# Hybrid attention and recurrence layer with a routed top-8 expert mixture

A Trainium2 kernel in raw Bass, and a series of changes to it. Each change is traced through the code, then its result is given.

After the attention, recurrence and routing stages, an expert loop runs 64 blocks per pass, one block of up to 128 gathered tokens per expert, unrolled by `RING` = 4. The sync engine loads expert weights into four ring slots, the gpsimd queue gathers token rows into `xg` and scatters weighted rows from `y_sb` to `y_dram`, and the tensor engine transposes the tokens and runs the gate, up and down projections. The scalar engine copies `bank[5]` and the vector engine copies `bank[6]` into one of two `y_sb` buffers, scaled by `slot_gate`. Counting semaphores order all of this: `y_mm` counts finished blocks (starting at `RING - 1`), `y_ready` counts copies into `y_sb` (two per block), and `scattered` and `gathered` count DMA completions by block parity. When the scatters are done, `picked` is loaded from `y_dram` and summed per token.

## The inputs

The reference program's inputs, by name, type and shape:

~~~text
x_prompt: float32 [1, 128, 1024]
x_sample: float32 [1, 256, 1024]
cache_k: float32 [1, 1, 128, 8, 64]
cache_v: float32 [1, 1, 128, 8, 64]
state_h_fwd: float32 [1, 1, 512]
state_h_bwd: float32 [1, 1, 512]
c: float32 [1, 1024]
c_ctx: float32 [1024]
norm1_g: float32 [1, 1024]
norm2_g: float32 [1, 1024]
final_g: float32 [1024]
w_ada: float32 [1, 1024, 6144]
b_ada: float32 [1, 6144]
w_in: float32 [1, 1024, 4608]
rpb: float32 [1, 8, 15, 31]
conv_w: float32 [1, 4, 512]
conv_b: float32 [1, 512]
rg_wa: float32 [1, 2, 8, 64, 64]
rg_ba: float32 [1, 2, 512]
rg_wx: float32 [1, 2, 8, 64, 64]
rg_bx: float32 [1, 2, 512]
rg_lam: float32 [1, 2, 512]
w_pa: float32 [1, 512, 1024]
w_pb: float32 [1, 512, 1024]
w_out: float32 [1, 1024, 1024]
w_router: float32 [1, 1024, 64]
b_router: float32 [1, 64]
w_gate_e: float32 [1, 64, 1024, 256]
w_up_e: float32 [1, 64, 1024, 256]
w_down_e: float32 [1, 64, 256, 1024]
w_gate_s: float32 [1, 1024, 256]
w_up_s: float32 [1, 1024, 256]
w_down_s: float32 [1, 256, 1024]
~~~

## The kernel

This version passes the check below. Parts that the changes do not touch are left out, as marked.

~~~python
from contextlib import ExitStack
import concourse.bass as bass
from concourse import mybir
F32 = mybir.dt.float32
BF16 = mybir.dt.bfloat16
I32 = mybir.dt.int32
ALU = mybir.AluOpType
ACT = mybir.ActivationFunctionType
AX = mybir.AxisListType.X
P = 128
D = 1024
KD = D // P
NCTX, NLAT = 128, 256
NTOK = NCTX + NLAT
TT = NTOK // P
H, DH = 8, 64
DATT = H * DH
GW = 64
KH, KW = 8, 16
DRNN = 512
CT = DRNN // P
NE, TOPK, NG = 64, 8, 8
GE = NE // NG
FE = 256
EPS = 1e-6
RG_C = 8.0
SCALED = 2.5
BIG = 1e30
CAP = P
MAXPASS = NTOK // CAP
RING = 4
NBLK = NE * MAXPASS
RC = 387
LAT0 = 131
NTAB = NBLK + 3
NVEC = 52
LOWEST = -3.0e38
NSTEP = 24
def hybrid_step(nc, x_prompt, x_sample, cache_k, cache_v, state_f, state_b, c, c_ctx,
# ... lines 40 to 44 left out
    with ctx:
        KB = 1024
        arena = ctx.enter_context(nc.sbuf_tensor("arena", [P, 207 * 256 + 160], F32))
        base = 16512
        def at(name, shape, kb, dt=F32):
            return nc.alloc_sbuf_tensor_at(name, shape, dt, offset=int(base + kb * KB))
        def sem(name):
            return ctx.enter_context(nc.semaphore(name))
        bank = [ctx.enter_context(nc.psum_tensor(f"bank{i}", [P, 512], F32)) for i in range(8)]
# ... lines 54 to 59 left out
        def little(name, shape, dt=F32, size=4):
            n = 1
            for s in shape[1:]:
                n *= s
            t = at(name, shape, place[0], dt)
            place[0] += ((n * size + 31) // 32 * 32) / KB
            assert place[0] <= limit[0], name
            return t
# ... lines 68 to 96 left out
        npass_i = little("npass_i", [P, 1], I32)
        slot_val = little("slot_val", [P, RING])
        slot_row = little("slot_row", [P, RING], I32)
        slot_tok = little("slot_tok", [P, RING], I32)
        slot_gate = little("slot_gate", [P, RING])
        EX = 44
        SLOTS = 3
# ... lines 104 to 136 left out
        ring_at = [72, 48, 24, 0]
        ring_w = [at(f"ring_w{i}", [P, 2, KD, FE], EX + ring_at[i]) for i in range(RING)]
        ring_d = [at(f"ring_d{i}", [P, 2, D], EX + ring_at[i] + 16) for i in range(RING)]
        xg = [at(f"xg{i}", [P, D], EX + 96 + 4 * i) for i in range(2)]
        hs_t = at("hs_t", [P, 2, NTOK], EX + 104)
        hs_g = at("hs_g", [P, 2, NTOK], EX + 107)
        h2_row = at("h2_row", [P, TT, D], EX + 112)
        xg_t = [at(f"xg_t{i}", [P, KD, CAP], EX + 104 + 4 * i) for i in range(2)]
        y_sb = [at(f"y_sb{i}", [P, D], EX + 112 + 4 * i) for i in range(2)]
        act_sb = at("act_sb", [P, 2, FE], EX + 120)
        silu_sb = at("silu_sb", [P, 2, FE], EX + 122)
# ... lines 148 to 181 left out
        rpb_dram = nc.dram_tensor("rpb_dram", (7 * H, GW * P), F32, kind="Internal").ap()
        h2_dram = nc.dram_tensor("h2_dram", (NTOK, D), F32, kind="Internal").ap()
        y_dram = nc.dram_tensor("y_dram", (NTOK * TOPK, D), F32, kind="Internal").ap()
# ... lines 185 to 196 left out
        S = {n: sem(n) for n in """x_loaded cond_loaded vec_loaded cache_loaded bias_loaded block_loaded
# ... lines 198 to 208 left out
            dve_step pool_turn sp_turn num_step onehot_ready idx_mm idx_ready xgt_mm xgt_evac gu_mm silu_done act_ready
            at_mm at_evac y_mm y_ready x2_ready y_done out_stored""".split()}
        stream_ready = [sem(f"stream_ready{i}") for i in range(SLOTS)]
        gathered = [sem(f"gathered{i}") for i in range(2)]
        scattered = [sem(f"scattered{i}") for i in range(2)]
        picked_loaded = [sem(f"picked_loaded{i}") for i in range(TT)]
        ring_ready = [sem(f"ring_ready{i}") for i in range(RING)]
        block = ctx.enter_context(nc.Block())
        def link(eng, s):
            count = [0]
            def go(ins):
                count[0] += 1
                ins.then_inc(s, 1)
                eng.wait_ge(s, count[0])
            return go
        def unit(s):
            return (s, 0) if s < H else ((s - H) // 2, 1 + (s - H) % 2)
        def half_rows(h):
            return slice(DH * (h % 2), DH * (h % 2) + DH)
        def out_rows(t):
            return y_prompt[0] if t == 0 else y_sample[0, (t - 1) * P:t * P, :]
        @block.sync
        def _(sp):
            def stream_item(n):
                kind, i = items[n]
                slot, ready = stream[n % SLOTS], stream_ready[n % SLOTS]
                if n >= SLOTS:
                    sp.wait_ge(S[used[n - SLOTS][0]], used[n - SLOTS][1])
                cols = slice(i * 512, (i + 1) * 512)
                as_k = {"pa": 4, "pb": 4}.get(kind, KD)
                dst = slot[:, :].rearrange("p (k n) -> p k n", k=as_k)
                if kind == "ada":
                    sp.dma_start(dst, w_ada[0].rearrange("(p k) n -> p k n", k=KD)[:, :, cols]).then_inc(ready, 16)
                    if i >= 2:
                        sp.wait_ge(S["ada_row"], i - 1)
                    sp.dma_start(b_row[:, i % 2, :], b_ada[0:1, cols].to_broadcast([2, 512])).then_inc(ready, 16)
                elif kind == "in":
                    sp.dma_start(dst, w_in[0].rearrange("(p k) n -> p k n", k=KD)[:, :, cols]).then_inc(ready, 16)
                elif kind in ("pa", "pb"):
                    w = w_pa if kind == "pa" else w_pb
                    sp.dma_start(dst, w[0].rearrange("(k p) n -> p k n", p=P)).then_inc(ready, 16)
                elif kind == "out":
                    sp.dma_start(dst, w_out[0].rearrange("(k p) n -> p k n", p=P)[:, :, cols]).then_inc(ready, 16)
                elif kind == "sgu":
                    sp.dma_start(slot[:, 0:2048], w_gate_s[0].rearrange("(p k) n -> p (k n)", k=KD)).then_inc(ready, 16)
                    sp.dma_start(slot[:, 2048:4096], w_up_s[0].rearrange("(p k) n -> p (k n)", k=KD)).then_inc(ready, 16)
                else:
                    sp.dma_start(slot[:, 0:2048].rearrange("p (k n) -> p k n", k=2),
                                 w_down_s[0].rearrange("(k p) n -> p k n", p=P)).then_inc(ready, 16)
            for n in range(len(items)):
                stream_item(n)
            sp.wait_ge(S["npass_ready"], 1)
            passes = sp.value_load(npass_i[0:1, 0:1], min_val=1, max_val=MAXPASS)
            sp.wait_ge(S["shd_mm"], 6)
            sp.wait_ge(S["h2r_mm"], 6)
            with sp.Fori(0, passes) as pas:
                with sp.Fori(0, NE // RING) as b:
                    for u in range(RING):
                        sp.wait_ge(S["y_mm"], pas * NE + b * RING + u)
                        sp.sem_inc(S["sp_turn"], 1)
                        e = bass.ds(b * RING + u, 1)
                        sp.dma_start(ring_w[u][:, 0, :, :].rearrange("p k n -> p (k n)"),
                                     w_gate_e[0, e].rearrange("a (p k) n -> (a p) (k n)", k=KD)).then_inc(ring_ready[u], 16)
                        sp.dma_start(ring_w[u][:, 1, :, :].rearrange("p k n -> p (k n)"),
                                     w_up_e[0, e].rearrange("a (p k) n -> (a p) (k n)", k=KD)).then_inc(ring_ready[u], 16)
                        sp.dma_start(ring_d[u][:, :, :],
                                     w_down_e[0, e].rearrange("a (k p) n -> p (a k) n", p=P)).then_inc(ring_ready[u], 16)
            for s in scattered:
                sp.wait_ge(s, passes * (NE // 2 * 16))
            by_token = y_dram.rearrange("(t p k) n -> t p (k n)", p=P, k=TOPK)
            for t in range(TT):
                sp.dma_start(picked[:, t, :, :].rearrange("p k n -> p (k n)"), by_token[t]).then_inc(picked_loaded[t], 16)
            for t in range(TT):
                sp.wait_ge(S["y_done"], t + 1)
                sp.dma_start(out_rows(t), x_sb[:, t, :]).then_inc(S["out_stored"], 16)
            sp.wait_ge(S["out_stored"], 16 * TT)
        @block.gpsimd
        def _(pool):
            go = link(pool, S["pool_step"])
            go(pool.memset(ident[:, :], 0.0))
            pool.affine_select(out=ident[:, :], in_=ident[:, :], compare_op=ALU.not_equal, fill=1.0, base=0,
                               pattern=[[-1, P]], channel_multiplier=1).then_inc(S["ident_made"], 1)
            go(pool.memset(pick[:, :, :], 0.0))
            pool.affine_select(out=pick[:, :, :], in_=pick[:, :, :], compare_op=ALU.not_equal, fill=1.0, base=0,
                               pattern=[[-1, 2], [0, P]], channel_multiplier=1).then_inc(S["pick_made"], 1)
            pool.memset(minus_half[:, :], -0.5).then_inc(S["consts"], 1)
            pool.memset(quarter[:, :], 0.25).then_inc(S["consts"], 1)
            pool.memset(one[:, :], 1.0).then_inc(S["consts"], 1)
            pool.memset(rpb_pad[:, :], 0.0).then_inc(S["rpb_zero"], 1)
            pool.memset(block_w[:, :, :, :, :], 0.0).then_inc(S["blocks_zero"], 1)
            go(pool.memset(col_mask[:, :], 0.0))
            for r in range(2):
                rows = slice(GW * r, GW * r + GW)
                low = col_mask[rows, 0:GW - KW]
                go(pool.affine_select(out=low, in_=low, compare_op=ALU.is_ge, fill=-BIG, base=KW // 2,
                                      pattern=[[1, GW - KW]], channel_multiplier=-1))
                high = col_mask[rows, KW:GW]
                ins = pool.affine_select(out=high, in_=high, compare_op=ALU.is_ge, fill=-BIG, base=KW // 2 - 1 - KW,
                                         pattern=[[-1, GW - KW]], channel_multiplier=1)
                ins.then_inc(S["mask_made"], 1)
            pool.wait_ge(S["mask_made"], 2)
            pool.memset(xr_pad[:, :, 0:2], 0.0).then_inc(S["pads_zero"], 1)
            pool.memset(xr_pad[:, :, NCTX + 2:LAT0 + 2], 0.0).then_inc(S["pads_zero"], 1)
            pool.memset(xr_pad[:, :, RC + 2:RC + 3], 0.0).then_inc(S["pads_zero"], 1)
            def rms(n, summed):
                pool.wait_ge(summed, TT)
                go(pool.tensor_scalar(rstd[:, n, :], sumsq[:, n, :], 1.0 / D, EPS, ALU.mult, ALU.add))
                pool.tensor_tensor(rstd[:, n, :], rstd[:, n, :], minus_half[:, :], ALU.pow).then_inc(S[f"rstd{n + 1}"], 1)
            pool.wait_ge(S["consts"], 3)
            rms(0, S["sumsq1"])
            pool.wait_ge(S["merge_done"], KD)
            pool.wait_ge(S["m_spread"], 6)
            pool.wait_ge(S["merge_mm"], KD)
            pool.iota(slot_no[:, :, :], [[0, TT], [1, CAP]], base=0, channel_multiplier=0,
                      allow_small_or_imprecise_dtypes=True).then_inc(S["tables_made"], 1)
            pool.iota(tok_i[:, 0, :], [[P, TT]], base=0, channel_multiplier=1).then_inc(S["tables_made"], 1)
            pool.memset(ones_row[:, :], 1.0).then_inc(S["tables_made"], 1)
            pool.memset(ones_b[:, :], 1.0).then_inc(S["tables_made"], 1)
            go(pool.memset(before_f[:, :], 1.0))
            go(pool.affine_select(out=before_f[:, :], in_=before_f[:, :], compare_op=ALU.is_gt, fill=0.0, base=0,
                                  pattern=[[1, P]], channel_multiplier=-1))
            pool.tensor_copy(before[:, :], before_f[:, :]).then_inc(S["tables_made"], 1)
            pool.memset(group_score[:, :, 8:16], LOWEST).then_inc(S["tables_made"], 1)
            rms(1, S["sumsq2"])
            for i in range(2):
                pool.memset(xg[i][:, :], 0.0).then_inc(S["xg_zero"], 1)
            pool.wait_ge(S["npass_ready"], 1)
            passes = pool.value_load(npass_i[0:1, 0:1], min_val=1, max_val=MAXPASS)
            pool.wait_ge(S["h2_stored"], 16 * TT)
            pool.wait_ge(S["xg_zero"], 2)
            def gather(i, u):
                pool.wait_ge(S["idx_ready"], i + 1)
                pool.sem_inc(S["pool_turn"], 1)
                pool.indirect_dma_start(xg[u % 2][:, :], None, h2_dram[:, :],
                                        bass.IndirectOffsetOnAxis(ap=slot_tok[:, u % RING:u % RING + 1], axis=0),
                                        bounds_check=NTOK - 1, oob_is_err=False).then_inc(gathered[u % 2], 16)
            gather(0, 0)
            gather(1, 1)
            with pool.Fori(0, passes * (NE // RING)) as b:
                for u in range(RING):
                    i = b * RING + u
                    pool.wait_ge(S["xgt_mm"], i + 1)
                    gather(i + 2, u + 2)
                    pool.wait_ge(S["y_ready"], 2 * i + 2)
                    pool.sem_inc(S["pool_turn"], 1)
                    pool.indirect_dma_start(y_dram[:, :],
                                            bass.IndirectOffsetOnAxis(ap=slot_row[:, u:u + 1], axis=0),
                                            y_sb[u % 2][:, :], None, bounds_check=NTOK * TOPK - 1,
                                            oob_is_err=False).then_inc(scattered[u % 2], 16)
            for s in gathered:
                pool.wait_ge(s, passes * (NE // 2 * 16) + 16)
                pool.sem_inc(S["pool_turn"], 1)
            rms(2, S["sumsq3"])
        @block.scalar
        def _(act):
            for t in range(TT):
                src = x_prompt[0] if t == 0 else x_sample[0, (t - 1) * P:t * P, :]
                act.dma_start(x_sb[:, t, :], src).then_inc(S["x_loaded"], 16)
            act.dma_start(cond_raw[:, 0, :], c_ctx.rearrange("(p k) -> p k", k=KD)).then_inc(S["cond_loaded"], 16)
            act.dma_start(cond_raw[:, 1, :], c[0].rearrange("(p k) -> p k", k=KD)).then_inc(S["cond_loaded"], 16)
            act.dma_start(g1_sb[:, :], norm1_g[0].rearrange("(p k) -> p k", k=KD)).then_inc(S["cond_loaded"], 16)
            act.dma_start(g2_sb[:, :], norm2_g[0].rearrange("(p k) -> p k", k=KD)).then_inc(S["cond_loaded"], 16)
            at_row = 0
            for ap, n in ((conv_w[0], 16), (conv_b, 4), (rg_ba[0], 8), (rg_bx[0], 8), (rg_lam[0], 8),
                          (state_f[0], 4), (state_b[0], 4)):
                act.dma_start(vec_rows[at_row:at_row + n, :], ap.rearrange("a (t p) -> (a t) p", p=P)).then_inc(S["vec_loaded"], 16)
                at_row += n
            act.wait_ge(S["rpb_zero"], 1)
            for d in range(7):
                act.dma_start(rpb_pad[d * H:(d + 1) * H, P // 2 - KW:P // 2 + KW - 1],
                              rpb[0, :, d + 4, :]).then_inc(S["rpb_loaded"], 16)
            act.wait_ge(S["rpb_loaded"], 7 * 16)
            act.dma_start(rpb_dram.rearrange("r (w c) -> r w c", c=P),
                          rpb_pad[:, :].unsqueeze(1).to_broadcast([7 * H, GW, P])).then_inc(S["rpb_stored"], 16)
# ... lines 383 to 394 left out
            def squares(n, junk, signal):
                for t in range(TT):
                    act.activation(junk[:, t, :], x_sb[:, t, :], ACT.Square,
                                   accum_out=sumsq[:, n, t:t + 1]).then_inc(signal, 1)
# ... lines 399 to 406 left out
            def mod_copy(i):
                act.wait_ge(S["m_spread"], i + 1)
                act.activation(mod_t[:, i, :, :].rearrange("p k c -> p (k c)"), bank[7][:, 0:2 * KD],
                               ACT.Copy).then_inc(S["mod_copied"], 1)
# ... lines 411 to 497 left out
            def spread_copy(i, dst, scale):
                for n in range(4):
                    at_n = n + (4 if i == 5 else 0)
                    act.wait_ge(S["bc_mm"], at_n + 1)
                    act.activation(dst[:, n // 2, 512 * (n % 2):512 * (n % 2) + 512], bank[4 + n % 2][:, :],
                                   ACT.Copy, scale=scale).then_inc(S["bc_evac"], 1)
# ... lines 504 to 520 left out
            for t in range(TT):
                for half in range(2):
                    n = 2 * t + half
                    act.wait_ge(S["h2r_mm"], n + 1)
                    act.activation(h2_row[:, t, 512 * half:512 * half + 512], bank[6 + n % 2][:, :],
                                   ACT.Copy).then_inc(S["h2r_evac"], 1)
                act.wait_ge(S["h2r_evac"], 2 * t + 2)
                act.dma_start(h2_dram[t * P:(t + 1) * P, :], h2_row[:, t, :]).then_inc(S["h2_stored"], 16)
            for m in range(2):
                act.wait_ge(S["sh_mm"], m + 1)
                act.activation(hs_g[:, m, :], bank[2 + m][:, 0:NTOK], ACT.Silu).then_inc(S["sh_silu"], 1)
            act.wait_ge(S["kv_stored"], 32)
            for n in range(6):
                act.wait_ge(S["shd_mm"], n + 1)
                act.activation(shared_sb[:, n // 2, 512 * (n % 2):512 * (n % 2) + 512], bank[6 + n % 2][:, :],
                               ACT.Copy).then_inc(S["shd_evac"], 1)
            act.wait_ge(S["npass_ready"], 1)
            passes = act.value_load(npass_i[0:1, 0:1], min_val=1, max_val=MAXPASS)
            act.wait_ge(S["h2_stored"], 16 * TT)
            def x_half(i, u):
                act.wait_ge(S["xgt_mm"], i + 1)
                act.activation(xg_t[u % 2][:, 0:4, :].rearrange("p k s -> p (k s)"), bank[0][:, :],
                               ACT.Copy).then_inc(S["xgt_evac"], 1)
            x_half(0, 0)
            with act.Fori(0, passes * (NE // RING)) as b:
                for u in range(RING):
                    i = b * RING + u
                    act.wait_ge(S["gu_mm"], i + 1)
                    act.activation(silu_sb[:, u % 2, :], bank[2 + u % 2][:, 0:FE], ACT.Silu).then_inc(S["silu_done"], 1)
                    x_half(i + 1, u + 1)
                    act.wait_ge(S["y_mm"], i + RING)
                    act.wait_ge(scattered[u % 2], 32 * b + 16 * (u // 2))
                    act.wait_ge(S["idx_ready"], i + 1)
                    act.activation(y_sb[u % 2][:, 0:512], bank[5][:, :], ACT.Copy,
                                   scale=slot_gate[:, u:u + 1]).then_inc(S["y_ready"], 1)
            act.wait_ge(S["x2_ready"], 3)
            for t in range(TT):
                act.activation(picked[:, t, 1, :], x_sb[:, t, :], ACT.Square,
                               accum_out=sumsq[:, 2, t:t + 1]).then_inc(S["sumsq3"], 1)
            act.wait_ge(S["hl_stored"], 32)
        @block.tensor
        def _(pe):
            def arrived(it):
                pe.wait_ge(stream_ready[slot_of[it]], ready_at[it])
                return stream[slot_of[it]]
            pe.wait_ge(S["ident_made"], 1)
            pe.wait_ge(S["vec_loaded"], 7 * 16)
            pe.transpose(bank[7][:, 0:NVEC], vec_rows[:, :], ident[0:NVEC, 0:NVEC]).then_inc(S["vec_mm"], 1)
            for t in range(TT):
                pe.wait_ge(S["xhat1"], t + 1)
                for half in range(2):
                    for j in range(4):
                        k = 4 * half + j
                        mm = pe.transpose(bank[2 * t + half][:, j * P:(j + 1) * P], xhat[:, t, k:D:KD], ident[:, :])
                    mm.then_inc(S["xt1"], 1)
            def modulation(i):
                for half in range(2):
                    cidx = 2 * i + half
                    w = arrived(("ada", cidx))
                    if cidx == 0:
                        pe.wait_ge(S["cond_silu"], 1)
                    else:
# ... lines 583 to 588 left out
                if i in (2, 5):
# ... lines 590 to 598 left out
                    pe.wait_ge(S["bc_mm"], at_n + 1)
                    pe.sem_inc(S["m_spread"], 1)
                else:
                    if i == 0:
# ... lines 603 to 638 left out
            def scores(s):
                h, t = unit(s)
                rows = half_rows(h)
                if s >= 2:
                    pe.wait_ge(S["exp_done"], s - 1)
                q = q_t[rows, h // 2, t * P:(t + 1) * P]
                if t == 0:
                    mm = pe.matmul(bank[s % 2][:, 0:NCTX], q, k_t[rows, h // 2, 0:NCTX], start=True, stop=True)
                else:
                    pe.matmul(bank[s % 2][:, 0:NLAT], q, k_t[rows, h // 2, NCTX:NTOK], start=True, stop=True)
                    mm = pe.matmul(bank[s % 2][:, NLAT:384], q, ck_t[rows, h // 2, :], start=True, stop=True)
                mm.then_inc(S["s_mm"], 1)
            def turn(s):
                pe.wait_ge(S["p_ready"], s + 1)
                if s >= 2:
                    pe.wait_ge(S["pt_evac"], s - 1)
                for j in range(1 if s < H else 3):
                    mm = pe.transpose(bank[4 + s % 2][:, j * P:(j + 1) * P], e_sb[:, s % 2, j * P:(j + 1) * P], ident[:, :])
                mm.then_inc(S["pt_mm"], 1)
            def values(s):
                h, t = unit(s)
                rows = half_rows(h)
                pe.wait_ge(S["pt_evac"], s + 1)
                if s >= 2:
                    pe.wait_ge(S["o_evac"], s - 1)
                heads = slice(h * DH, (h + 1) * DH)
                vs = [v_sb[:, 0, heads]] if t == 0 else [v_sb[:, 1, heads], v_sb[:, 2, heads], cv_sb[:, heads]]
                for j, v in enumerate(vs):
                    mm = pe.matmul(bank[6 + s % 2][rows, 0:P], v, pt_sb[:, s % 2, j * P:(j + 1) * P],
                                   start=(j == 0), stop=(j == len(vs) - 1))
                mm.then_inc(S["o_mm"], 1)
# ... lines 670 to 746 left out
            for m in range(4):
                kind, half = divmod(m, 2)
                for k in range(KD):
                    mm = pe.matmul(bank[2 + m][:, 0:NTOK], w[:, kind * 2048 + k * FE + half * P:kind * 2048 + k * FE + (half + 1) * P],
                                   h2_t[:, k, :], start=(k == 0), stop=(k == KD - 1))
                mm.then_inc(S["sh_mm"], 1)
            pe.wait_ge(S["chosen_ready"], 1)
            pe.wait_ge(S["tables_made"], 6)
            for t in range(TT + 1):
                lhs = [ones_b] * min(t, TT) + [before] * (t < TT)
                for j, m in enumerate(lhs):
                    mm = pe.matmul(bank[1][:, t * NE:(t + 1) * NE], m[:, :], chosen_b[:, j, :],
                                   start=(j == 0), stop=(j == len(lhs) - 1))
            mm.then_inc(S["rank_mm"], 1)
            w = arrived(("sd", 0))
            pe.wait_ge(S["sh_act"], 2)
            for n in range(6):
                t, half = divmod(n, 2)
                if n < 2:
                    pe.wait_ge(S["h2r_evac"], 5 + n)
                else:
                    pe.wait_ge(S["shd_evac"], n - 1)
                for k in range(2):
                    mm = pe.matmul(bank[6 + n % 2][:, :], hs_t[:, k, t * P:(t + 1) * P],
                                   w[:, k * D + 512 * half:k * D + 512 * half + 512], start=(k == 0), stop=(k == 1))
                mm.then_inc(S["shd_mm"], 1)
            pe.wait_ge(S["npass_ready"], 1)
            passes = pe.value_load(npass_i[0:1, 0:1], min_val=1, max_val=MAXPASS)
            pe.wait_ge(S["shd_evac"], 6)
            pe.wait_ge(S["tables_ready"], 1)
            pe.sem_inc(S["y_mm"], RING - 1)
            def block_rows(i, u):
                pe.wait_ge(S["onehot_ready"], i + 1)
                for t in range(TT):
                    mm = pe.matmul(bank[7][:, 0:5], onehot[u % 2][:, t, :], row_tab[:, bass.ds(i, 1), t, :]
                                   .rearrange("p a c -> p (a c)"), start=(t == 0), stop=(t == TT - 1))
                mm.then_inc(S["idx_mm"], 1)
            def turn_tokens(b, u):
                pe.wait_ge(gathered[u % 2], 32 * b + 16 * (u // 2 + 1))
                for k in range(KD):
                    mm = pe.transpose(bank[k // 4][:, (k % 4) * P:(k % 4 + 1) * P], xg[u % 2][:, k * P:(k + 1) * P], ident[:, :])
                mm.then_inc(S["xgt_mm"], 1)
            block_rows(0, 0)
            pe.wait_ge(S["idx_ready"], 1)
            block_rows(1, 1)
            turn_tokens(0, 0)
            with pe.Fori(0, passes * (NE // RING)) as b:
                for u in range(RING):
                    i = b * RING + u
                    pe.wait_ge(ring_ready[u], 48 * b + 48)
                    pe.wait_ge(S["xgt_evac"], 2 * i + 2)
                    for k in range(KD):
                        mm = pe.matmul(bank[2 + u % 2][:, :].rearrange("p (g n) -> p g n", g=2), xg_t[u % 2][:, k, :],
                                       ring_w[u][:, :, k, :], start=(k == 0), stop=(k == KD - 1))
                    mm.then_inc(S["gu_mm"], 1)
                    turn_tokens(b, u + 1)
                    pe.wait_ge(S["act_ready"], i + 1)
                    for k in range(2):
                        mm = pe.transpose(bank[4][:, k * P:(k + 1) * P], act_sb[:, u % 2, k * P:(k + 1) * P], ident[:, :])
                    mm.then_inc(S["at_mm"], 1)
                    pe.wait_ge(S["idx_ready"], i + 2)
                    block_rows(i + 2, u + 2)
                    pe.wait_ge(S["at_evac"], i + 1)
                    pe.wait_ge(S["y_ready"], 2 * i)
                    for half in range(2):
                        for k in range(2):
                            mm = pe.matmul(bank[5 + half][:, :], act_t[:, u % 2, k, :], ring_d[u][:, k, 512 * half:512 * half + 512],
                                           start=(k == 0), stop=(k == 1))
                    mm.then_inc(S["y_mm"], 1)
        @block.vector
        def _(dve):
            go = link(dve, S["dve_step"])
            CW, CB, BA, BX, LAM, H0 = 0, 16, 20, 28, 36, 44
            dve.wait_ge(S["vec_mm"], 1)
            dve.tensor_copy(vec_t[:, :], bank[7][:, 0:NVEC]).then_inc(S["vec_copied"], 1)
            dve.wait_ge(S["vec_copied"], 1)
            go(dve.tensor_scalar(neg_lam[:, :], vec_t[:, LAM:LAM + 8], -1.0, None, ALU.mult))
            dve.tensor_tensor(abs_lam[:, :], vec_t[:, LAM:LAM + 8], neg_lam[:, :], ALU.max).then_inc(S["soft_in"], 1)
            go(dve.tensor_scalar(half_b[:, :], vec_t[:, BA:BA + 16], 0.5, None, ALU.mult))
            def normalise(n, t, signal):
                dve.tensor_scalar(xhat[:, t, :], x_sb[:, t, :], rstd[:, n, t:t + 1], None, ALU.mult).then_inc(signal, 1)
            dve.wait_ge(S["rstd1"], 1)
            dve.wait_ge(S["sumsq1"], 3)
            for t in range(TT):
                normalise(0, t, S["xhat1"])
            dve.wait_ge(S["soft_ln"], 1)
            go(dve.scalar_tensor_tensor(softplus[:, :], neg_lam[:, :], 0.0, softplus[:, :], ALU.max, ALU.add))
            go(dve.tensor_scalar(decay2[:, :], softplus[:, :], -RG_C, None, ALU.mult))
            dve.tensor_scalar(decay[:, :], softplus[:, :], -RG_C / 2, None, ALU.mult).then_inc(S["decay_ready"], 1)
            def row(cidx):
                dve.wait_ge(S["ada_mm"], cidx + 1)
                if cidx % 2 == 0 and cidx:
                    dve.wait_ge(S["m_spread"], cidx // 2)
                dve.tensor_tensor(m_row[:, 512 * (cidx % 2):512 * (cidx % 2) + 512], bank[6][0:2, :],
                                  b_row[:, cidx % 2, :], ALU.add).then_inc(S["ada_row"], 1)
            for cidx in range(4):
                row(cidx)
            def scales(dst, i, g):
                dve.wait_ge(S["cond_loaded"], 64)
                go(dve.scalar_tensor_tensor(dst[:, :, :], mod_t[:, i, :, :], 1.0,
                                            g[:, :].unsqueeze(2).to_broadcast([P, KD, 2]), ALU.add, ALU.mult))
# ... lines 848 to 1002 left out
            for t in range(TT):
# ... lines 1004 to 1010 left out
                go(dve.tensor_copy(col(4), g_rest[:, t, :]))
            for pas in range(1, MAXPASS):
                go(dve.tensor_copy(row_tab[:, pas * NE:(pas + 1) * NE, :, :], row_tab[:, 0:NE, :, :]))
            dve.wait_ge(S["rank_mm"], 1)
            go(dve.scalar_tensor_tensor(rank_f[:, :, :], bank[1][:, 0:TT * NE].rearrange("p (t e) -> p t e", t=TT), 1.0,
                                        chosen[:, :, :], ALU.add, ALU.mult))
            for pas in range(MAXPASS):
                go(dve.tensor_scalar(rank_tab[:, pas * NE:(pas + 1) * NE, :].rearrange("p e t -> p t e"), rank_f[:, :, :],
                                     -1.0 - CAP * pas, None, ALU.add))
            go(dve.memset(rank_tab[:, NBLK:NTAB, :], -1.0))
            go(dve.tensor_reduce(npass_f[:, 0:1], bank[1][:, TT * NE:(TT + 1) * NE], AX, ALU.max))
# ... lines 1022 to 1025 left out
            dve.engine_nop().then_inc(S["npass_ready"], 1)
            passes = dve.value_load(npass_i[0:1, 0:1], min_val=1, max_val=MAXPASS)
            def select(i, u):
                dve.tensor_tensor(onehot[u % 2][:, :, :], slot_no[:, :, :],
                                  rank_tab[:, bass.ds(i, 1), :].rearrange("p a t -> p (a t)").unsqueeze(2)
                                  .to_broadcast([P, TT, CAP]), ALU.is_equal).then_inc(S["onehot_ready"], 1)
            def numbers(i, u):
                u = u % RING
                dve.wait_ge(S["idx_mm"], i + 1)
                dve.tensor_reduce(slot_val[:, u:u + 1], bank[7][:, 0:2], AX, ALU.add).then_inc(S["num_step"], 1)
                dve.tensor_reduce(slot_gate[:, u:u + 1], bank[7][:, 2:5], AX, ALU.add).then_inc(S["num_step"], 1)
                dve.wait_ge(S["num_step"], 3 * i + 2)
                dve.tensor_scalar(slot_row[:, u:u + 1], slot_val[:, u:u + 1], float(128 * 128), None, ALU.add).then_inc(S["num_step"], 1)
                dve.wait_ge(S["num_step"], 3 * i + 3)
                dve.tensor_single_scalar(slot_tok[:, u:u + 1], slot_row[:, u:u + 1], 3,
                                         op=ALU.logical_shift_right).then_inc(S["idx_ready"], 1)
            def x_half(i, u):
                dve.wait_ge(S["xgt_mm"], i + 1)
                dve.tensor_copy(xg_t[u % 2][:, 4:8, :].rearrange("p k s -> p (k s)"), bank[1][:, :]).then_inc(S["xgt_evac"], 1)
            select(0, 0)
            select(1, 1)
            numbers(0, 0)
            select(2, 2)
            numbers(1, 1)
            x_half(0, 0)
            with dve.Fori(0, passes * (NE // RING)) as b:
                for u in range(RING):
                    i = b * RING + u
                    dve.wait_ge(S["silu_done"], i + 1)
                    dve.tensor_tensor(act_sb[:, u % 2, :], silu_sb[:, u % 2, :], bank[2 + u % 2][:, FE:2 * FE],
                                      ALU.mult).then_inc(S["act_ready"], 1)
                    x_half(i + 1, u + 1)
                    dve.wait_ge(S["at_mm"], i + 1)
                    dve.tensor_copy(act_t[:, u % 2, :, :].rearrange("p k s -> p (k s)"), bank[4][:, 0:FE]).then_inc(S["at_evac"], 1)
                    dve.wait_ge(scattered[u % 2], 32 * b + 16 * (u // 2))
                    numbers(i + 2, u + 2)
                    select(i + 3, u + 3)
                    dve.wait_ge(S["y_mm"], i + RING)
                    dve.wait_ge(scattered[u % 2], 32 * b + 16 * (u // 2))
                    dve.tensor_scalar(y_sb[u % 2][:, 512:D], bank[6][:, :], slot_gate[:, u:u + 1], None,
                                      ALU.mult).then_inc(S["y_ready"], 1)
            for t in range(TT):
                dve.wait_ge(picked_loaded[t], 16)
                if t == 0:
                    dve.wait_ge(S["shd_evac"], 6)
                    dve.wait_ge(S["bc_evac"], 8)
                for k in range(TOPK):
                    go(dve.tensor_tensor(shared_sb[:, t, :], shared_sb[:, t, :], picked[:, t, k, :], ALU.add))
                go(dve.tensor_tensor(shared_sb[:, t, :], shared_sb[:, t, :], gate_ffn[:, int(t > 0), :], ALU.mult))
                dve.tensor_tensor(x_sb[:, t, :], x_sb[:, t, :], shared_sb[:, t, :], ALU.add).then_inc(S["x2_ready"], 1)
            dve.wait_ge(S["rstd3"], 1)
            dve.wait_ge(S["sumsq3"], 3)
            for t in range(TT):
                dve.scalar_tensor_tensor(x_sb[:, t, :], x_sb[:, t, :], rstd[:, 2, t:t + 1], final_g_sb[:, :],
                                         ALU.mult, ALU.mult).then_inc(S["y_done"], 1)
_INS = ['x_prompt', 'x_sample', 'cache_k', 'cache_v', 'state_h_fwd', 'state_h_bwd', 'c', 'c_ctx', 'norm1_g', 'norm2_g',
        'final_g', 'w_ada', 'b_ada', 'w_in', 'rpb', 'conv_w', 'conv_b', 'rg_wa', 'rg_ba', 'rg_wx', 'rg_bx', 'rg_lam',
        'w_pa', 'w_pb', 'w_out', 'w_router', 'b_router', 'w_gate_e', 'w_up_e', 'w_down_e', 'w_gate_s', 'w_up_s', 'w_down_s']
_OUTS = [(1, 128, 1024), (1, 256, 1024), (1, 1, 128, 8, 64), (1, 1, 128, 8, 64), (1, 1, 512), (1, 1, 512)]
def kernel(**inputs):
    import numpy as _np
    import concourse.bacc as _bacc
    from concourse import mybir as _mybir
    from concourse.bass_utils import run_bass_kernel_spmd as _run
    nc = _bacc.Bacc("TRN2", target_bir_lowering=False, num_devices=1)
    arrays, args = {}, []
    for name in _INS:
        a = _np.ascontiguousarray(inputs[name])
        arrays[f"in_{name}_dram"] = a
        args.append(nc.dram_tensor(f"in_{name}_dram", a.shape, _mybir.dt.from_np(a.dtype), kind="ExternalInput").ap())
    for i, shape in enumerate(_OUTS):
        args.append(nc.dram_tensor(f"out_{i}_dram", shape, _mybir.dt.float32, kind="ExternalOutput").ap())
# ... lines 1098 to 1101 left out
~~~

## The check

Each version is built for the chip and then run in the instruction-level simulator with its race detector on. The run must end, and the outputs must be finite and agree with the reference within bounds. A version can fail by a data race (a PSUM bank conflict among them), a semaphore race, a deadlock, NaN or inf, wrong values, a read of memory that it has not written, or a refusal by the build. The simulator fills memory that was never written with NaN and refuses most reads of bytes that still belong to an earlier tile.

## Change 1, to the kernel above

~~~diff
--- before.py
+++ after.py
@@ -807,7 +807,7 @@
                     pe.wait_ge(S["idx_ready"], i + 2)
                     block_rows(i + 2, u + 2)
                     pe.wait_ge(S["at_evac"], i + 1)
-                    pe.wait_ge(S["y_ready"], 2 * i)
+                    pe.wait_ge(S["y_ready"], 2 * i + 2)
                     for half in range(2):
                         for k in range(2):
                             mm = pe.matmul(bank[5 + half][:, :], act_t[:, u % 2, k, :], ring_d[u][:, k, 512 * half:512 * half + 512],
~~~

In the expert loop, the tensor engine's wait on `y_ready` ahead of the down-projection matmuls rises from `2 * i` to `2 * i + 2`. Two things are to be checked: whether `y_ready` can reach `2 * i + 2` before that iteration's own increment of `y_mm`, and whether the `y_mm` waits ahead of both `y_sb` writes can be met while the tensor engine stands there.

`y_ready` is raised by one in two places: the scalar engine's copy of `bank[5]` into `y_sb[u % 2][:, 0:512]`, and the vector engine's `tensor_scalar` of `bank[6]` into `y_sb[u % 2][:, 512:D]`. Nothing puts a count into it before the loop. At block 0 the raised threshold is 2, and there is no earlier block, so both of block 0's own copies are needed.

Each of those copies stands behind `wait_ge(S["y_mm"], i + RING)`, which asks for 4 at block 0. The line `pe.sem_inc(S["y_mm"], RING - 1)` supplied 3. The fourth count comes from `mm.then_inc(S["y_mm"], 1)` on the down-projection matmuls, and these follow the raised wait in the tensor engine's stream.

The circle is closed. The tensor engine waits for two copies, the copies wait for one finished block, and that block lies behind the tensor engine's wait. The gpsimd queue also waits for `y_ready` at 2 before its first scatter, and the sync engine cannot refill slot 0 for block 4 until `y_mm` is 4. Nothing can move.

Verdict: it deadlocks.

Result: the version deadlocked.

~~~text
DeadlockException: Deadlock detected!
simulate(): machine quiescent with 21 timeline(s) still parked — deadlock:
  Core 0: ACT waits for PE, PE waits for ACT.
  The program has branches, so an instruction said to be still to come may never run.
  Core 0: ACT is stuck at I-938 (RegisterAlu, just before kernel.py:554): y_mm (Sem206) is 3 and must be >= 4. PE I-2244 (Matmult, kernel.py:813) would add 1, but comes 3 instructions after I-2241, where PE is stuck; 3 more instructions would add to it.
  Core 0: PE is stuck at I-2241 (Matmult, kernel.py:813): y_ready (Sem207) is 0 and must be >= 2. ACT I-941 (Activation, kernel.py:554) would add 1, but comes 2 instructions after I-938, where ACT is stuck; 7 more instructions would add to it.
[cut]
~~~

## Change 2, to the kernel above

~~~diff
--- before.py
+++ after.py
@@ -264,7 +264,7 @@
             with sp.Fori(0, passes) as pas:
                 with sp.Fori(0, NE // RING) as b:
                     for u in range(RING):
-                        sp.wait_ge(S["y_mm"], pas * NE + b * RING + u)
+                        sp.wait_ge(S["y_mm"], pas * NE + b * RING + (u + 1))
                         sp.sem_inc(S["sp_turn"], 1)
                         e = bass.ds(b * RING + u, 1)
                         sp.dma_start(ring_w[u][:, 0, :, :].rearrange("p k n -> p (k n)"),
@@ -274,7 +274,7 @@
                         sp.dma_start(ring_d[u][:, :, :],
                                      w_down_e[0, e].rearrange("a (k p) n -> p (a k) n", p=P)).then_inc(ring_ready[u], 16)
             for s in scattered:
-                sp.wait_ge(s, passes * (NE // 2 * 16))
+                sp.wait_ge(s, passes * (NE // 2 * 16) + 16)
             by_token = y_dram.rearrange("(t p k) n -> t p (k n)", p=P, k=TOPK)
             for t in range(TT):
                 sp.dma_start(picked[:, t, :, :].rearrange("p k n -> p (k n)"), by_token[t]).then_inc(picked_loaded[t], 16)
@@ -336,6 +336,8 @@
             passes = pool.value_load(npass_i[0:1, 0:1], min_val=1, max_val=MAXPASS)
             pool.wait_ge(S["h2_stored"], 16 * TT)
             pool.wait_ge(S["xg_zero"], 2)
+            for i in range(2):
+                pool.dma_start(y_sb[i][:, 0:KD], h2_dram[0:P, 0:KD]).then_inc(scattered[i], 16)
             def gather(i, u):
                 pool.wait_ge(S["idx_ready"], i + 1)
                 pool.sem_inc(S["pool_turn"], 1)
@@ -349,7 +351,7 @@
                     i = b * RING + u
                     pool.wait_ge(S["xgt_mm"], i + 1)
                     gather(i + 2, u + 2)
-                    pool.wait_ge(S["y_ready"], 2 * i + 2)
+                    pool.wait_ge(S["y_ready"], 2 * i + 4)
                     pool.sem_inc(S["pool_turn"], 1)
                     pool.indirect_dma_start(y_dram[:, :],
                                             bass.IndirectOffsetOnAxis(ap=slot_row[:, u:u + 1], axis=0),
@@ -548,8 +550,8 @@
                     act.wait_ge(S["gu_mm"], i + 1)
                     act.activation(silu_sb[:, u % 2, :], bank[2 + u % 2][:, 0:FE], ACT.Silu).then_inc(S["silu_done"], 1)
                     x_half(i + 1, u + 1)
-                    act.wait_ge(S["y_mm"], i + RING)
-                    act.wait_ge(scattered[u % 2], 32 * b + 16 * (u // 2))
+                    act.wait_ge(S["y_mm"], i + RING + 1)
+                    act.wait_ge(scattered[u % 2], 32 * b + 16 * (u // 2 + 1))
                     act.wait_ge(S["idx_ready"], i + 1)
                     act.activation(y_sb[u % 2][:, 0:512], bank[5][:, :], ACT.Copy,
                                    scale=slot_gate[:, u:u + 1]).then_inc(S["y_ready"], 1)
@@ -774,7 +776,8 @@
             passes = pe.value_load(npass_i[0:1, 0:1], min_val=1, max_val=MAXPASS)
             pe.wait_ge(S["shd_evac"], 6)
             pe.wait_ge(S["tables_ready"], 1)
-            pe.sem_inc(S["y_mm"], RING - 1)
+            pe.sem_inc(S["y_mm"], RING)
+            pe.sem_inc(S["y_ready"], 2)
             def block_rows(i, u):
                 pe.wait_ge(S["onehot_ready"], i + 1)
                 for t in range(TT):
@@ -1057,11 +1060,11 @@
                     x_half(i + 1, u + 1)
                     dve.wait_ge(S["at_mm"], i + 1)
                     dve.tensor_copy(act_t[:, u % 2, :, :].rearrange("p k s -> p (k s)"), bank[4][:, 0:FE]).then_inc(S["at_evac"], 1)
-                    dve.wait_ge(scattered[u % 2], 32 * b + 16 * (u // 2))
+                    dve.wait_ge(scattered[u % 2], 32 * b + 16 * (u // 2 + 1))
                     numbers(i + 2, u + 2)
                     select(i + 3, u + 3)
-                    dve.wait_ge(S["y_mm"], i + RING)
-                    dve.wait_ge(scattered[u % 2], 32 * b + 16 * (u // 2))
+                    dve.wait_ge(S["y_mm"], i + RING + 1)
+                    dve.wait_ge(scattered[u % 2], 32 * b + 16 * (u // 2 + 1))
                     dve.tensor_scalar(y_sb[u % 2][:, 512:D], bank[6][:, :], slot_gate[:, u:u + 1], None,
                                       ALU.mult).then_inc(S["y_ready"], 1)
             for t in range(TT):
~~~

The initial counts of `y_mm`, `y_ready` and `scattered` are raised, the last by two small loads into `y_sb`, and most waits on them are raised to match. Two things are to be checked: whether every raised `scattered` wait still covers the scatter that last read `y_sb` and `slot_row`, and whether the unedited `y_ready` wait of `2 * i` leaves `bank[5]` and `bank[6]` drained before the matmuls overwrite them.

Each `scattered` semaphore starts with 16 from its load. The threshold `32 * b + 16 * (u // 2 + 1)` is that 16 plus 16 for each of the `2 * b + u // 2` earlier scatters of the same parity. Block 2 asks for 32: the load and the scatter of block 0, the last reader of `y_sb[0]` and of the `slot_row` column that `numbers(4, 4)` rewrites. Blocks 0 and 1 ask for 16, which only the load can supply, because the scatters of blocks 0 and 1 need `y_ready` at 4 and 6, two initial counts plus two copies for each block up to and including their own. The sync engine's final threshold adds the same 16.

With two initial counts, `2 * i` covers copies only through block `i - 2`. Earlier in the iteration, however, the tensor engine waits for `act_ready` at `i + 1`. That multiply queues behind the vector engine's read of `bank[6]` for block `i - 1`, and it waits for a Silu queued behind the scalar engine's read of `bank[5]`. The Trainium skill's PSUM page calls both queues strict FIFO, so both banks are drained.

Verdict: it passes the check.

Result: the version passed the check.

## Change 3, to the kernel above

~~~diff
--- before.py
+++ after.py
@@ -349,7 +349,7 @@
                     i = b * RING + u
                     pool.wait_ge(S["xgt_mm"], i + 1)
                     gather(i + 2, u + 2)
-                    pool.wait_ge(S["y_ready"], 2 * i + 2)
+                    pool.wait_ge(S["y_ready"], 2 * i + 4)
                     pool.sem_inc(S["pool_turn"], 1)
                     pool.indirect_dma_start(y_dram[:, :],
                                             bass.IndirectOffsetOnAxis(ap=slot_row[:, u:u + 1], axis=0),
~~~

The gpsimd wait on `y_ready` before each scatter into `y_dram` rises from `2 * i + 2` to `2 * i + 4`. Two things are to be checked: whether the following block's evacuations can proceed through their `scattered` waits while the scatter of block `i` is held, and whether `y_ready` reaches `2 * i + 4` in every iteration, the last included.

The scatter of block `i` now waits for both copies of block `i + 1`. Those copies wait on `scattered` for block `i - 1`, the previous user of the same `y_sb` buffer, and not for block `i`. The scatter of block `i - 1` needs `y_ready` at `2 * i + 2`, that is, copies through block `i`. The gather of block `i + 2`, which `turn_tokens` needs in iteration `i + 1`, is issued above the held wait. The loop therefore advances with each scatter one block behind.

`y_ready` starts at zero and receives two counts per block, so N = 64 × `passes` blocks give exactly 2N. The last iteration, `i` = N - 1, asks for 2N + 2. No block N exists, and no other instruction raises `y_ready`.

The gpsimd queue stops at that wait. The last block has `u` = 3, so `scattered[1]` stays one scatter short of `passes * (NE // 2 * 16)`. The sync engine then never loads `picked`, the vector engine never gets past `picked_loaded[0]`, and the scalar engine never sees `x2_ready` at 3.

Verdict: it deadlocks.

Result: the version deadlocked.

~~~text
DeadlockException: Deadlock detected!
simulate(): machine quiescent with 11 timeline(s) still parked — deadlock:
  The program has branches, so an instruction said to be still to come may never run.
  Core 0: PL is stuck at I-503 (EventSemaphore, just before kernel.py:354): y_ready (Sem207) is 128 and must be >= 130. Everything found on this core that adds to it has run; DVE I-3343 (TensorScalarPtr, kernel.py:1065) is the last in program order.
  Core 0: SP is stuck at I-335 (DMACopy, kernel.py:280): scattered1 (Sem217) is 496 and must be >= 512. PL I-472 (DMACopy, kernel.py:354) adds 16 on each pass of its loop, and PL is stuck in that loop at I-503; 1 more instruction would add to it.
[cut]
~~~

## Change 4, to the kernel above

~~~diff
--- before.py
+++ after.py
@@ -264,7 +264,7 @@
             with sp.Fori(0, passes) as pas:
                 with sp.Fori(0, NE // RING) as b:
                     for u in range(RING):
-                        sp.wait_ge(S["y_mm"], pas * NE + b * RING + u)
+                        sp.wait_ge(S["y_mm"], pas * NE + b * RING + (u + 1))
                         sp.sem_inc(S["sp_turn"], 1)
                         e = bass.ds(b * RING + u, 1)
                         sp.dma_start(ring_w[u][:, 0, :, :].rearrange("p k n -> p (k n)"),
~~~

The sync engine's `y_mm` wait before loading each expert's weights into `ring_w[u]` and `ring_d[u]` rises by one. Two things are to be checked: whether `y_mm`, starting at `RING - 1`, reaches each raised threshold without needing the weights that the wait holds back, and whether each load still follows the last matmul that read the same ring slot.

`y_mm` is 3 plus the number of finished blocks. For the load of block `n` the threshold is now `n + 1`, which asks for `n - 2` finished blocks. Blocks 0, 1 and 2 load on the initial 3, which `pe.sem_inc(S["y_mm"], RING - 1)` supplies before the tensor engine's first wait on `ring_ready`. Block 3 needs block 0 finished, and block `n` needs block `n - 3`. In the loop the only weights that the tensor engine waits for are its own block's, by `ring_ready[u]`, so block `n - 3` needs weights whose load was issued three turns earlier. The last block, N - 1, needs N - 3 finished blocks, which finish without its load. Every threshold is reached.

Slot `u` was last read by block `n - 4`, and the original threshold of `n` already meant `n - 3` finished blocks, that one included. One more finished block only tightens this. The count sits on the block's last down matmul, and the Trainium skill's TensorE page has matmuls complete in program order, so all reads of `ring_w[u]` and `ring_d[u]` precede the load.

Verdict: it passes the check.

Result: the version passed the check.
